# A change to a kernel

A Trainium2 kernel in Tile for eight cores. Each change is traced through the code before it is run; then its result is given, and at the end why.

## The inputs

From the reference program:

~~~python
D_MODEL = 1024
BATCH = 1
SEQ = 2048
DEPTH = 1
MIX_WIDTH = D_MODEL
HGRN_WIDTH = D_MODEL // 2
HGRN_EXPAND = 128
HGRN_HEADS = HGRN_WIDTH // HGRN_EXPAND
HGRN_DV = HGRN_WIDTH // HGRN_HEADS
HGRN_CHUNK = 64
FOX_WIDTH = MIX_WIDTH - HGRN_WIDTH
FOX_HEAD_DIM = 64
FOX_HEADS = FOX_WIDTH // FOX_HEAD_DIM
Q_BLOCK = 128
D_FF = 4 * D_MODEL
NORM_EPS = 1e-6
SPLIT_SIZES = (HGRN_WIDTH, HGRN_WIDTH, HGRN_WIDTH, HGRN_WIDTH,
               FOX_WIDTH, FOX_WIDTH, FOX_WIDTH, FOX_HEADS)
IN_COLS = sum(SPLIT_SIZES)
SPLIT_POINTS = tuple(int(v) for v in np.cumsum(SPLIT_SIZES)[:-1])
kernel_name = "hymba_hgrn2_fox_hybrid"
_drawn_inputs = setup_float32
def setup_float32(seed: int = 0) -> dict:
    key = jax.random.key(0)
    ks = jax.random.split(key, 12)
    f32 = jnp.float32
    x = jax.random.normal(ks[0], (BATCH, SEQ, D_MODEL), f32)
    lower_bounds = 0.1 * jax.random.normal(ks[1], (DEPTH, HGRN_WIDTH), f32)
    norm1_w = 1.0 + 0.02 * jax.random.normal(ks[2], (DEPTH, D_MODEL), f32)
    w_in = jax.random.normal(ks[3], (DEPTH, D_MODEL, IN_COLS), f32) * D_MODEL ** -0.5
    fox_f_bias = jax.random.uniform(ks[4], (DEPTH, FOX_HEADS), f32, minval=0.0, maxval=3.0)
    q_norm_w = 1.0 + 0.02 * jax.random.normal(ks[5], (DEPTH, FOX_HEAD_DIM), f32)
    k_norm_w = 1.0 + 0.02 * jax.random.normal(ks[6], (DEPTH, FOX_HEAD_DIM), f32)
    hgrn_norm_w = 1.0 + 0.02 * jax.random.normal(ks[7], (DEPTH, HGRN_DV), f32)
    w_out = jax.random.normal(ks[8], (DEPTH, MIX_WIDTH, D_MODEL), f32) * MIX_WIDTH ** -0.5
    norm2_w = 1.0 + 0.02 * jax.random.normal(ks[9], (DEPTH, D_MODEL), f32)
    w_up = jax.random.normal(ks[10], (DEPTH, D_MODEL, D_FF), f32) * D_MODEL ** -0.5
    w_down = jax.random.normal(ks[11], (DEPTH, D_FF, D_MODEL), f32) * D_FF ** -0.5
    return {"x": x, "lower_bounds": lower_bounds, "norm1_w": norm1_w, "w_in": w_in,
            "fox_f_bias": fox_f_bias, "q_norm_w": q_norm_w, "k_norm_w": k_norm_w,
            "hgrn_norm_w": hgrn_norm_w, "w_out": w_out, "norm2_w": norm2_w,
            "w_up": w_up, "w_down": w_down}
def setup_float32(seed=0):
    import zlib
    import numpy as np
    out = dict(_drawn_inputs(seed))
    spreads = {}
    factors = {'q_norm_w': 8.0, 'k_norm_w': 8.0, 'hgrn_norm_w': 6.681, 'norm2_w': 3.372}
    for name, (base, spread) in spreads.items():
        noise = np.random.default_rng([zlib.crc32(name.encode()), seed]).standard_normal(out[name].shape)
        drawn = base * np.exp(spread * noise) if base else spread * noise
        out[name] = __import__('jax').numpy.asarray(drawn.astype(out[name].dtype))
    for name, factor in factors.items():
        out[name] = (out[name] * factor).astype(out[name].dtype)
    return out
def setup_inputs():
    return {k: jnp.asarray(v).astype(jnp.bfloat16) for k, v in setup_float32(0).items()}
~~~

## The kernel

This version passes the check below. Parts that the changes do not touch are left out, as marked.

~~~python
import concourse.bass as bass
import concourse.tile as tile
from concourse import mybir
from concourse.masks import make_identity
BF = mybir.dt.bfloat16
F32 = mybir.dt.float32
I32 = mybir.dt.int32
U16 = mybir.dt.uint16
ALU = mybir.AluOpType
ACT = mybir.ActivationFunctionType
AX = mybir.AxisListType
GROUPS = [list(range(8))]
NEG = -1.0e30
KB = 1024
BOOSTS = {'out': -10, 'level': -65, 'hq': 5, 'up': -20, 'const': 65, 'exp3': -70, 'att1': 45, 'head': 70, 'inc': -65, 'att0': 45, 'gate': 10, 'exp2': -65, 'att3': -30, '': -20, 'exp0': 65, 'hf': 25, 'fox': 20, 'exp1': -30, 'hout': 20, 'state': -10}
def input_shard_spec():
    return {"x": (None, ("core_a", "core_b", "hbm"), None)}
class Plan:
    LAT = 0.16
    def __init__(self, start, slots, boosts):
        self.start, self.slots, self.steps, self.boosts, self.tag = start, dict(slots), [], boosts, ""
    def add(self, eng, dur, fn=None, deps=(), take=(), give=(), lat=None, at=0.0, boost=0.0):
        deps = [d for d in (deps if isinstance(deps, (list, tuple)) else [deps]) if d is not None]
        self.steps.append(dict(i=len(self.steps), eng=eng, dur=dur, fn=fn, deps=deps, take=list(take), give=list(give),
                               lat=self.LAT if lat is None else lat, at=at, boost=boost, tag=self.tag))
        return len(self.steps) - 1
    def run(self):
        st = self.steps
        succ = [[] for _ in st]
        for s in st:
            for d in s["deps"]:
                succ[d].append(s["i"])
        for s in reversed(st):
            s["tail"] = s["dur"] + max([st[j]["tail"] + s["lat"] for j in succ[s["i"]]], default=0.0) + s["boost"]
            s["key"] = -s["tail"] - self.boosts.get(s["tag"], 0.0)
        missing = [len(s["deps"]) for s in st]
        ready = [s["at"] for s in st]
        open_ = {s["i"] for s in st if not s["deps"]}
        free = {}
        now, done, events, order = self.start, 0, [], []
        while done < len(st):
            started = True
            while started:
                started = False
                for i in sorted(open_, key=lambda i: st[i]["key"]):
                    s = st[i]
                    if ready[i] > now + 1e-9 or free.get(s["eng"], 0.0) > now + 1e-9:
                        continue
                    if any(self.slots[r] < s["take"].count(r) for r in s["take"]):
# ... lines 50 to 53 left out
                    end = now + s["dur"]
                    if s["eng"] != "-":
                        free[s["eng"]] = end
                    events.append((end, i))
                    order.append((now, s["key"], i))
                    started = True
                    break
            nxt = [e for e, _ in events] + [ready[i] for i in open_ if ready[i] > now + 1e-9]
            assert nxt, "plan is stuck"
            now = max(now, min(nxt))
            for e, i in [ev for ev in events if ev[0] <= now + 1e-9]:
                events.remove((e, i))
# ... lines 66 to 68 left out
                for j in succ[i]:
                    missing[j] -= 1
                    ready[j] = max(ready[j], e + st[i]["lat"])
                    if missing[j] == 0:
                        open_.add(j)
# ... lines 74 to 77 left out
def kernel(tc, ins, outs):
# ... lines 79 to 82 left out
    V, S, T, G, DMA = nc.vector, nc.scalar, nc.tensor, nc.gpsimd, nc.sync
    pid = nc.partition_id()
    def act(out, in_, f, **kw):
        return S.activation(out, in_, f, **kw)
    P = tc.alloc_tile_pool(name="persist", bufs=1)
    W = tc.alloc_tile_pool(name="wts", bufs=1)
    PS = tc.alloc_tile_pool(name="ps", bufs=1, space=bass.MemoryType.PSUM)
    def bank(tag, bufs, dt=F32):
        return PS.tile([128, 512 if dt == F32 else 1024], dt, tag=tag, bufs=bufs, name=tag)
    S.preload_act_table_set("natural_log_exp_and_others")
    warm = P.tile([128, 512], BF, name="warm")
# ... lines 94 to 98 left out
    def wtile(name, off, n=512):
        return W.tile([128, 8, n], BF, name=name, offset=off * KB)
    def wload(t, c0, k0=0, k1=8):
        return DMA.dma_start(out=t[:, k0:k1, :], in_=wsrc[:, k0:k1, c0:c0 + t.shape[2]])
# ... lines 103 to 105 left out
    w1r = P.tile([8, 128], BF, name="w1r")
    DMA.dma_start(out=w1r[:], in_=ins["norm1_w"][0].rearrange("(k p) -> k p", p=128))
    x_sb = P.tile([128, 2, 1024], BF, name="x_sb")
# ... lines 109 to 111 left out
    wload(wq_f, 2048, 2, 4)
    wload(wl_f, 3584)
    fbias = P.tile([128, 8], BF, name="fbias")
    DMA.dma_start(out=fbias[:], in_=ins["fox_f_bias"][0:1, :].to_broadcast([128, 8]))
    wload(wq_f, 2048, 4, 8)
    qnw = P.tile([128, 64], BF, name="qnw")
    knw = P.tile([128, 64], BF, name="knw")
    hnw = P.tile([128, 128], BF, name="hnw")
    DMA.dma_start(out=qnw[:], in_=ins["q_norm_w"][0:1, :].to_broadcast([128, 64]))
    DMA.dma_start(out=knw[:], in_=ins["k_norm_w"][0:1, :].to_broadcast([128, 64]))
    wload(wk_f, 2560)
    ident = P.tile([128, 128], BF, name="ident")
    make_identity(nc, ident[:])
    eps = P.tile([128, 1], F32, name="eps")
    G.memset(eps[:], 1e-6)
    one = P.tile([128, 1], F32, name="one")
    G.memset(one[:], 1.0)
    onesf = P.tile([128, 128], F32, name="onesf")
    G.memset(onesf[:], 1.0)
    tri = P.tile([128, 128], F32, name="tri")
    G.memset(tri[:], 1.0)
    G.affine_select(out=tri[:], in_=tri[:], compare_op=ALU.is_ge, fill=0.0, base=0,
                    pattern=[[1, 128]], channel_multiplier=-1)
    negtab = P.tile([128, 8, 8], F32, name="negtab")
    G.memset(negtab[:], 0.0)
    G.affine_select(out=negtab[:], in_=negtab[:], compare_op=ALU.is_gt, fill=NEG, base=0,
                    pattern=[[1, 8], [-1, 8]], channel_multiplier=0)
    lttab = P.tile([128, 8, 8], F32, name="lttab")
    G.memset(lttab[:], 1.0)
    G.affine_select(out=lttab[:], in_=lttab[:], compare_op=ALU.is_gt, fill=0.0, base=0,
                    pattern=[[1, 8], [-1, 8]], channel_multiplier=0)
    M = tc.alloc_tile_pool(name="reused", bufs=1)
    kT = M.tile([128, 8, 256], BF, name="kT", offset=0)
    q1T = M.tile([128, 8, 256], BF, name="q1T", offset=4 * KB)
    vaug = M.tile([128, 8, 2, 128], BF, name="vaug", offset=8 * KB)
    hT = M.tile([128, 2, 8, 128], BF, name="hT", offset=12 * KB)
    sall = M.tile([128, 8, 524], BF, name="sall", offset=16 * KB)
    K = tc.alloc_tile_pool(name="work", bufs=1)
    tall = K.tile([128, 8, 8], F32, name="tall")
    oall = P.tile([128, 8, 256], BF, name="oall")
    vf = vaug[:].rearrange("p r t c -> p r (t c)")
    qaug = W.tile([128, 2, 8, 128], BF, name="qaug", offset=57 * KB)
    kaug = W.tile([128, 2, 8, 128], BF, name="kaug", offset=61 * KB)
    V.memset(qaug[:, :, :, 64:128], 0.0)
    V.memset(kaug[:, :, :, 64:128], 0.0)
    V.memset(qaug[:, :, :, 67:70], 1.0)
    V.memset(kaug[:, :, :, 64:67], 1.0)
    A = K.tile([128, 8, 128], BF, name="A")
    A10 = K.tile([128, 4, 128], BF, name="A10")
    qqs = [K.tile([128, 1024], BF, name=f"qq{i}") for i in range(2)]
    kks = [K.tile([128, 1024], BF, name=f"kk{i}") for i in range(2)]
    mts = [K.tile([128, 4, 67], BF, name=f"mt{i}") for i in range(2)]
    maskq = P.tile([128, 128], BF, name="maskq")
    G.memset(maskq[:], 0.0)
    G.affine_select(out=maskq[:], in_=maskq[:], compare_op=ALU.is_ge, fill=NEG, base=0,
                    pattern=[[-1, 128]], channel_multiplier=1)
    maskT = P.tile([128, 128], BF, name="maskT")
    G.memset(maskT[:], 0.0)
    G.affine_select(out=maskT[:], in_=maskT[:], compare_op=ALU.is_ge, fill=NEG, base=0,
                    pattern=[[1, 128]], channel_multiplier=-1)
    coll = tc.collective(replica_groups=GROUPS, shared_outs=[kT[:], q1T[:], vaug[:], tall[:], sall[:], oall[0:64]], sems=6)
    cc = coll.__enter__()
    sem_t, sem_q, sem_k, sem_v, sem_s, sem_o = cc.sems
    def gather(dst, src, sem):
        cc.remote_dma_broadcast_einops(dst, src, remote_sem=sem, repeat="R p f -> S p R f")
        cc.wait_inc(sem, 16, acquire=[dst])
    def exchange(dst, src, sem):
        inc = cc.remote_dma_broadcast_einops(dst, src, remote_sem=sem, rearrange="R p S f -> S p R f")
        cc.wait_inc(sem, inc, acquire=[dst])
    w1T = K.tile([128, 8], F32, name="w1T")
    ss1 = K.tile([128, 2], F32, name="ss1")
    rs1 = P.tile([128, 2], F32, name="rs1")
    ng = P.tile([128, 8], F32, name="ng")
    lt = P.tile([128, 8], F32, name="lt")
    zf = K.tile([128, 2, 8], F32, name="zf")
    lff = K.tile([128, 2, 8], F32, name="lff")
    lfa = K.tile([128, 2, 8], F32, name="lfa")
    cl = K.tile([128, 24], F32, name="cl")
    tot = K.tile([128, 8, 8], F32, name="tot")
    off = K.tile([128, 8], F32, name="off")
    qkw = P.tile([128, 64], F32, name="qkw")
    ssf = K.tile([128, 4, 8], F32, name="ssf")
    rsf = K.tile([128, 4, 8], F32, name="rsf")
    qT_h = K.tile([128, 1024], BF, name="qT_h")
    kT_h = K.tile([128, 1024], BF, name="kT_h")
    fT_h = K.tile([128, 1024], BF, name="fT_h")
    v_h = K.tile([128, 2, 512], BF, name="v_h")
    G2 = K.tile([128, 2, 512], BF, name="G2")
    Bc = K.tile([128, 1024], F32, name="Bc")
    rB = K.tile([128, 256], F32, name="rB")
    mx = K.tile([128, 16, 4], F32, name="mx")
    m = K.tile([128, 16], F32, name="m")
    oT = K.tile([64, 2048], BF, name="oT")
    send = K.tile([128, 524], BF, name="send")
    sin = K.tile([128, 512], BF, name="sin")
    qs = K.tile([128, 1024], BF, name="qs")
    mixT = P.tile([128, 4, 256], BF, name="mixT")
    ssh = K.tile([128, 8], F32, name="ssh")
    rsh = K.tile([128, 8], F32, name="rsh")
    w2bc = P.tile([128, 1024], BF, name="w2bc")
    lmask = P.tile([128, 8, 128], U16, name="lmask")
    wo_h = W.tile([128, 4, 1024], BF, name="wo_h", offset=64 * KB)
    wo_f = W.tile([128, 4, 1024], BF, name="wo_f", offset=72 * KB)
    kTf = kT[:].rearrange("p r f -> p (r f)")
    qTf = q1T[:].rearrange("p r f -> p (r f)")
    vtok = vaug[:].rearrange("p r t c -> p (r t) c")
    B4 = Bc[:].rearrange("p (h w) -> p h w", h=4)
    rb2 = rB[:].unsqueeze(1).to_broadcast([128, 2, 256])
    HS = [64, 32, 16, 8, 4, 2, 1, 0]
    pid_v = V.partition_id()
    def f4k():
        return K.tile([128, 1024], F32, name="f4k", tag="f4k", bufs=3)
    def m4k():
        return K.tile([128, 1024], F32, name="m4k", tag="m4k", bufs=3)
    def f2k():
        return K.tile([128, 512], F32, name="f2k", tag="f2k", bufs=4)
    def b2k():
        return K.tile([128, 1024], BF, name="b2k", tag="b2k", bufs=5)
    def bk(dt=F32):
        return bank("bk", 8, dt)
    def heads(ap):
        return ap.rearrange("p (h c) -> p h c", h=8)
    def two(ap):
        return ap.rearrange("p (a f) -> p a f", a=2)
    def blk(ap, w):
        return ap.rearrange("p (n w) -> p n w", w=w)
    def rstd_of(out, ss, n):
        act(out, ss, ACT.Ln, scale=1.0 / n, bias=eps[:])
        act(out, out, ACT.Exp, scale=-0.5)
    def after(late, early, why):
        tc.add_manual_dep(late.ins, early.ins.name,
                          mybir.DependencyInfo(mybir.DependencyClass.Sync, mybir.DependencyReason.DATA), reason=why)
    plan = Plan(11.5, dict(bk=8, f4k=3, m4k=3, f2k=4, b2k=5, pT=4, relu=3), BOOSTS)
    add = plan.add
    R = {}
    def put(key, fn):
        def run():
            R[key] = fn()
        return run
    def seq(*fns):
        def run():
            for f in fns:
                f()
        return run
    inflight = []
    def load(dur, mk, deps=(), prev=[None]):
        def run():
            d = mk()
            if len(inflight) >= 3:
                after(d, inflight[-3], "bounded load queue")
            inflight.append(d)
        prev[0] = add("D", dur, run, deps=list(deps) + [prev[0]], lat=0.0, at=18.4)
        return add("-", 0.0, deps=[prev[0]], lat=1.2)
    def wloads(w, c0):
        return [load(0.8, lambda k=k: wload(w, c0, k, k + 2)) for k in range(0, 8, 2)]
    at_q = [add("-", 0.0, at=14.6, lat=0.0), add("-", 0.0, at=16.6, lat=0.0)]
    at_l = add("-", 0.0, at=15.2, lat=0.0)
    at_k = add("-", 0.0, at=19.4, lat=0.0)
    l_vf = wloads(wv_f, 3072)
    l_fh = wloads(wf_h, 512)
    l_qh = wloads(wq_h, 0)
    plan.tag = "head"
    def t_w1():
        R["pw"] = bk(BF)
        T.transpose(R["pw"][:, 0:8], w1r[:], ident[0:8, 0:8])
    a = add("PE", 0.12, t_w1, take=["bk"], at=11.6)
    w1 = add("V", 0.08, lambda: V.tensor_copy(w1T[:], R["pw"][:, 0:8]), [a], give=["bk"])
    hts = []
    for t in range(2):
        def t_x(t=t):
            R["pt", t], R["pu", t] = bk(BF), bk(BF)
            for k in range(8):
                T.transpose(R["pt" if k < 5 else "pu", t][:, k * 128:(k + 1) * 128], x_sb[:, t, k * 128:(k + 1) * 128], ident[:])
        def h_v(t=t):
            V.tensor_tensor(out=hT[:, t, 0:5], in0=R["pt", t][:, 0:640].rearrange("p (k f) -> p k f", k=5),
                            in1=w1T[:, 0:5].unsqueeze(2).to_broadcast([128, 5, 128]), op=ALU.mult)
        def h_s(t=t):
            for k in range(5, 8):
                act(hT[:, t, k, :], R["pu", t][:, k * 128:(k + 1) * 128], ACT.Copy, scale=w1T[:, k:k + 1])
        a = add("PE", 0.7, t_x, take=["bk", "bk"], at=12.0 + 0.7 * t)
        hts.append([add("V", 0.74, h_v, [a, w1], give=["bk"]), add("S", 0.76, h_s, [a, w1], give=["bk"])])
    sq = []
    for t in range(2):
        sq.append(add("S", 1.04, lambda t=t: act(b2k()[:], x_sb[:, t, :], ACT.Square, accum_out=ss1[:, t:t + 1]), at=11.5 + t))
    rs = add("S", 0.45, lambda: rstd_of(rs1[:], ss1[:], 1024), sq)
    def idx():
        V.tensor_copy(ng[:].unsqueeze(1), negtab[:, bass.ds(pid_v, 1), :])
        V.tensor_copy(lt[:].unsqueeze(1), lttab[:, bass.ds(pid_v, 1), :])
    ix = add("V", 0.15, idx, at=14.0)
    def f_mm():
        R["fl"] = bk()
        for t in range(2):
            for k in range(8):
                T.matmul(R["fl"][:, t * 8:t * 8 + 8], lhsT=hT[:, t, k, :], rhs=wl_f[:, k, :], start=(k == 0), stop=(k == 7))
    def f_z():
        for t in range(2):
            V.scalar_tensor_tensor(out=zf[:, t, :], in0=R["fl"][:, t * 8:t * 8 + 8], scalar=rs1[:, t:t + 1], in1=fbias[:],
                                   op0=ALU.mult, op1=ALU.add)
    def log1p_exp(a, zin):
        act(a, zin, ACT.Abs)
        act(a, a, ACT.Exp, scale=-1.0)
        act(a, a, ACT.Ln, bias=one[:])
    def min_sub(out, zin, a):
        return V.scalar_tensor_tensor(out=out, in0=zin, scalar=0.0, in1=a, op0=ALU.min, op1=ALU.subtract)
    a = add("PE", 1.2, f_mm, hts[0] + hts[1] + [at_l], take=["bk"])
    a = add("V", 0.28, f_z, [a, rs], give=["bk"])
    a = add("S", 0.7, lambda: log1p_exp(lfa[:], zf[:]), [a])
    a = add("V", 0.09, lambda: min_sub(lff[:], zf[:], lfa[:]), [a])
    def c_mm():
        cps = R["cps"] = bk()
        T.matmul(cps[:, 0:8], lhsT=onesf[:], rhs=lff[:, 0, :], start=True, stop=False)
        T.matmul(cps[:, 0:8], lhsT=onesf[:], rhs=lff[:, 1, :], start=False, stop=True)
        T.matmul(cps[:, 8:16], lhsT=tri[:], rhs=lff[:, 0, :], start=True, stop=True)
        T.matmul(cps[:, 16:24], lhsT=onesf[:], rhs=lff[:, 0, :], start=True, stop=False)
        T.matmul(cps[:, 16:24], lhsT=tri[:], rhs=lff[:, 1, :], start=False, stop=True)
    a = add("PE", 1.0, c_mm, [a], take=["bk"])
    clc = add("V", 0.09, lambda: V.tensor_copy(cl[:], R["cps"][:, 0:24]), [a], give=["bk"])
    a = add("G", 0.1, lambda: gather(tall[:], cl[:, 0:8], sem_t), [clc])
    a = add("D", 0.3, None, [a], lat=2.0)
    t_in = a
    def bcast(dur, fn, deps, lat=1.6):
        g = add("G", 0.1, fn, deps, lat=0.5)
        return add("D", dur, None, [g], lat=lat)
    plan.tag = "fox"
    kmsg, qmsg, vmsg = [m4k()[:].bitcast(BF).rearrange("p (s f) -> p s f", s=8) for _ in range(3)]
    add("-", 0.0, take=["m4k"] * 3, at=0.0)
    wk = add("V", 0.14, lambda: V.scalar_tensor_tensor(out=qkw[:], in0=qnw[:], scalar=0.125, in1=knw[:],
                                                      op0=ALU.mult, op1=ALU.mult), at=16.2)
    def proj_half(key, w, t, half):
        if half == 0:
            R[key] = bk()
        for k in range(4 * half, 4 * half + 4):
            T.matmul(R[key][:], lhsT=hT[:, t, k, :], rhs=w[:, k, 0:512], start=(k == 0), stop=(k == 7))
    def tok_proj(key, w, t, deps0, deps1):
        a = add("PE", 1.05, lambda: proj_half(key, w, t, 0), deps0 + hts[t], take=["bk"])
        return add("PE", 1.05, lambda: proj_half(key, w, t, 1), deps1 + [a], lat=0.2)
    def head_norm(key, i, t, dep):
        def sqr():
            R["sq", i] = f2k()
            act(R["sq", i][:], R[key][:], ACT.Square, scale=rs1[:, t:t + 1])
        a = add("S", 0.57, sqr, [dep, rs], take=["f2k"])
        a = add("V", 0.6, lambda: V.tensor_reduce(out=ssf[:, i, :], in_=heads(R["sq", i][:]), axis=AX.X, op=ALU.add),
                [a], give=["f2k"])
        a = add("S", 0.45, lambda: rstd_of(rsf[:, i, :], ssf[:, i, :], 64), [a])
        return add("V", 0.13, lambda: V.tensor_scalar(rsf[:, i, :], rsf[:, i, :], rs1[:, t:t + 1], None, op0=ALU.mult), [a])
    def rbc(i):
        return rsf[:, i, :].unsqueeze(2).to_broadcast([128, 8, 64])
    def aug_T(aug, key):
        def run():
            R[key] = bk(BF)
            for h in range(8):
                T.transpose(R[key][:, h * 128:(h + 1) * 128], aug[:, key[1], h, :], ident[:])
        return run
    def msg(dst, key, eng):
        return lambda: eng(dst[:, :, key[1] * 128:(key[1] + 1) * 128], heads(R[key][:]))
    qms = []
# ... lines 368 to 370 left out
        def q_s(t=t):
            R["qt", t] = f2k()
            V.tensor_tensor(out=heads(R["qt", t][:]), in0=heads(R["qp", t][:]), in1=rbc(t), op=ALU.mult)
# ... lines 374 to 383 left out
        kas.append(add("V", 0.6, lambda t=t: V.tensor_tensor(out=kaug[:, t, :, 0:64], in0=heads(R["kp", t][:]),
                                                            in1=rbc(2 + t), op=ALU.mult), [a], give=["bk"]))
    cv = cl[:, 8:24].rearrange("p (t h) -> p t h", t=2)
    def split3(dep, dst, src, shape, nm, sign=-1.0, at_end=None):
        r = {}
        def start():
            r["r"] = K.tile(shape, F32, name=nm, bufs=2)
            V.tensor_scalar(r["r"][:], src, sign, None, op0=ALU.mult)
        a = add("V", 0.08, start, dep)
        for i in range(3):
            a = add("V", 0.08, lambda i=i: V.tensor_copy(dst[i], r["r"][:]), [a])
            if i < 2:
                a = add("V", 0.08, lambda i=i: V.tensor_tensor(out=r["r"][:], in0=r["r"][:], in1=dst[i], op=ALU.subtract), [a])
        return a
    a = add("V", 0.14, lambda: V.tensor_tensor(out=tot[:], in0=tall[:], in1=lt[:].unsqueeze(2).to_broadcast([128, 8, 8]),
                                              op=ALU.mult), [t_in, ix])
    a = add("V", 0.14, lambda: V.tensor_reduce(out=off[:], in_=tot[:].rearrange("p r h -> p h r"), axis=AX.X, op=ALU.add), [a])
    a = add("V", 0.09, lambda: V.tensor_tensor(out=cv, in0=cv, in1=off[:].unsqueeze(1).to_broadcast([128, 2, 8]), op=ALU.add), [a])
# ... lines 402 to 405 left out
        kms.append(add("V", 0.6, msg(kmsg, ("kT", t), V.tensor_copy), [a], give=["bk"]))
# ... lines 407 to 415 left out
    v_in = bcast(1.46, lambda: exchange(vf, vmsg, sem_v), vms + [von])
# ... lines 417 to 426 left out
    for nm, tl, d in [("mt0", mts[0], 0.26), ("mt1", mts[1], 0.26), ("qq0", qqs[0], 0.9), ("kk0", kks[0], 0.9),
                      ("qq1", qqs[1], 0.9), ("kk1", kks[1], 0.9), ("A", A, 0.9)]:
        zeros[nm] = add("G", d, lambda tl=tl: G.memset(tl[:], 0.0), at=16.0)
    def lm0():
        R["ios"], R["iot"] = [b2k()[:].bitcast(I32)[:, 0:128] for _ in range(2)]
        G.iota(R["ios"], pattern=[[0, 128]], base=0, channel_multiplier=1)
        G.iota(R["iot"], pattern=[[1, 128]], base=0, channel_multiplier=0)
    def lm1():
        R["xr"], R["xm"] = b2k()[:].bitcast(I32)[:, 0:128], f2k()[:, 0:128]
        V.tensor_tensor(out=R["xr"], in0=R["ios"], in1=R["iot"], op=ALU.bitwise_xor)
        V.tensor_copy(R["xm"], R["xr"])
    def lm3():
        for i, H in enumerate(HS):
            V.tensor_scalar(lmask[:, i, :], R["xm"], float(max(2 * H, 1)), None, op0=ALU.is_lt)
# ... lines 441 to 447 left out
    for t in range(2):
        def mk_dg(t=t):
            R["dg", t] = K.tile([128, 128], F32, name="dg", bufs=2)
            G.tensor_scalar(R["dg", t][:], ident[:], rs1[:, t:t + 1], None, op0=ALU.mult)
        dgs.append(add("G", 0.57, mk_dg, [rs]))
    def rb_mm():
        R["rps"] = bk()
        for t in range(2):
            T.matmul(R["rps"][:, t * 128:(t + 1) * 128], lhsT=onesf[:], rhs=R["dg", t][:], start=True, stop=True)
    a = add("PE", 0.43, rb_mm, dgs, take=["bk"])
    rbr = add("S", 0.28, lambda: S.copy(rB[:], R["rps"][:, 0:256]), [a], give=["bk"])
    def projT_unit(key, w, hp, hh):
        if hh == 0:
            R[key] = bk()
        c0 = (hp * 2 + hh) * 128
        for k in range(8):
            T.matmul(R[key][:, hh * 256:(hh + 1) * 256], lhsT=w[:, k, c0:c0 + 128],
                     rhs=hT[:, :, k, :], start=(k == 0), stop=(k == 7))
    def proj_T(key, w, hp, deps):
        a = add("PE", 1.05, lambda: projT_unit(key, w, hp, 0), deps + hts[0] + hts[1], take=["bk"])
        return add("PE", 1.05, lambda: projT_unit(key, w, hp, 1), [a])
    def f4s():
        R["z"], R["lf"], R["za"] = f4k(), f4k(), f4k()
# ... lines 471 to 475 left out
        a = add("V", 0.6, lambda hp=hp, sl=sl: V.tensor_tensor(out=two(R["z"][:, sl]), in0=two(R["fp", hp][:]), in1=rb2, op=ALU.mult),
                [a, rbr, f4], give=["bk"])
# ... lines 478 to 483 left out
            scans.append(add("V", 0.58, lambda hl=hl: V.tensor_tensor_scan(
                out=Bc[:, hl], data0=R["lf"][:, hl], data1=R["lf"][:, hl], initial=0.0, op0=ALU.add, op1=ALU.bypass), [lfd]))
# ... lines 486 to 493 left out
        qts.append(add("V", 0.6, lambda hp=hp: V.scalar_tensor_tensor(
            out=two(qT_h[:, hp * 512:(hp + 1) * 512]), in0=two(R["hq", hp][:]), scalar=128.0 ** -0.5, in1=rb2,
            op0=ALU.mult, op1=ALU.mult), [a, rbr], give=["bk"]))
# ... lines 497 to 502 left out
    def st_dif():
        R["sd"] = m4k()
        G.tensor_tensor(out=R["sd"][:].rearrange("p (h w) -> p h w", h=4), in0=B4[:, :, 255:256].to_broadcast([128, 4, 256]),
                        in1=B4, op=ALU.subtract)
    def st_exp():
        R["ke"] = b2k()
        act(R["ke"][:], R["sd"][:], ACT.Exp)
    def st_T():
        R["kep"] = bk(BF)
        for c in range(8):
            T.transpose(R["kep"][:, c * 128:(c + 1) * 128], R["ke"][:, c * 128:(c + 1) * 128], ident[:])
    def st_tok():
        R["ktok"] = b2k()
        S.copy(R["ktok"][:], R["kep"][:])
    def st_mm():
        R["sl"] = bk()
        for h in range(4):
            for t in range(2):
                c = (h * 2 + t) * 128
                T.matmul(R["sl"][:, h * 128:(h + 1) * 128], lhsT=R["ktok"][:, c:c + 128], rhs=v_h[:, t, h * 128:(h + 1) * 128],
                         start=(t == 0), stop=(t == 1))
    a = add("G", 1.85, st_dif, scans, take=["m4k"])
    a = add("S", 0.95, st_exp, [a], take=["b2k"], give=["m4k"])
    a = add("V", 0.6, lambda: V.tensor_tensor(out=R["ke"][:], in0=R["ke"][:], in1=kT_h[:], op=ALU.mult), [a] + kts)
# ... lines 527 to 533 left out
    def lv_dif(H):
        R["d", H] = m4k()
        Bv, dv = blk(Bc[:], 2 * H), blk(R["d", H][:], 2 * H)
        G.tensor_tensor(out=dv, in0=Bv, in1=Bv[:, :, H - 1:H].to_broadcast([128, 512 // H, 2 * H]), op=ALU.subtract)
    def lv_exp(H):
        R["E", H] = b2k()
        Ev, dv = blk(R["E", H][:], 2 * H), blk(R["d", H][:], 2 * H)
        act(Ev[:, :, 0:H], dv[:, :, 0:H], ACT.Exp, scale=-1.0)
        act(Ev[:, :, H:2 * H], dv[:, :, H:2 * H], ACT.Exp)
    def lv_qq(H, qq):
        W2 = 2 * H
        Ev = blk(R["E", H][:], W2)
        V.tensor_tensor(out=blk(qq[:], W2)[:, :, H:W2], in0=Ev[:, :, H:W2], in1=blk(qT_h[:], W2)[:, :, H:W2], op=ALU.mult)
    def lv_kk(H, kk):
        W2 = 2 * H
        Ev = blk(R["E", H][:], W2)
        G.tensor_tensor(out=blk(kk[:], W2)[:, :, 0:H], in0=Ev[:, :, 0:H], in1=blk(kT_h[:], W2)[:, :, 0:H], op=ALU.mult)
    def lv_mm(H, qq, kk):
        ps = R["l", H] = bk()
        if H == 128:
            for h in range(4):
                T.matmul(ps[:, h * 128:(h + 1) * 128], lhsT=kk[:, h * 256:h * 256 + 128],
                         rhs=qq[:, h * 256 + 128:h * 256 + 256], start=True, stop=True)
        else:
            for b in range(8):
                c = b * 128
                T.matmul(ps[:, b * 64:(b + 1) * 64], lhsT=kk[:, c:c + 128],
                         rhs=blk(qq[:, c:c + 128], 2 * H)[:, :, H:2 * H], start=True, stop=True)
# ... lines 562 to 595 left out
    a = add("V", 0.6, lambda: V.tensor_tensor(out=blk(qq[:], 2)[:, :, 1:2], in0=blk(fT_h[:], 2)[:, :, 1:2],
                                             in1=blk(qT_h[:], 2)[:, :, 1:2], op=ALU.mult), qts + fts + [last_mm[1]])
# ... lines 598 to 600 left out
    for half in range(2):
        def dg_mm(half=half):
            R["dm", half] = bk()
            for b in range(4):
                c = (half * 4 + b) * 128
                T.matmul(R["dm", half][:, b * 128:(b + 1) * 128], lhsT=kT_h[:, c:c + 128], rhs=qT_h[:, c:c + 128],
                         start=True, stop=True)
        a = add("PE", 0.27, dg_mm, kts + qts, take=["bk"])
        diag.append(add("V", 0.6, lambda half=half: V.copy_predicated(
            out=A[:, half * 4:half * 4 + 4, :], mask=lmask[:, 7:8, :].to_broadcast([128, 4, 128]),
            data=R["dm", half][:].rearrange("p (a b) -> p a b", a=4)), [a, p], give=["bk"]))
    plan.tag = "gate"
    def g_tiles():
        R["g"], R["sg"], R["sa"] = f4k(), f4k(), f4k()
    gt = add("-", 0.0, g_tiles, scans + kts + fts, take=["f4k"] * 3)
    gev = []
    for t in range(2):
        a = tok_proj(("hg", t), wg_h, t, l_gh[:2], l_gh[2:])
        gev.append(add("S", 0.57, lambda t=t: act(R["g"][:, t * 512:(t + 1) * 512], R["hg", t][:], ACT.Copy,
                                                  scale=rs1[:, t:t + 1]), [a, gt], give=["bk"]))
    a = add("S", 0.95, lambda: act(R["sa"][:], R["g"][:], ACT.Abs), gev)
    a = add("S", 0.95, lambda: act(R["sa"][:], R["sa"][:], ACT.Exp, scale=-1.0), [a])
    a = add("S", 1.04, lambda: act(R["sa"][:], R["sa"][:], ACT.Ln, bias=one[:]), [a])
    a = add("V", 1.14, lambda: min_sub(R["sg"][:], R["g"][:], R["sa"][:]), [a])
    a = add("S", 0.95, lambda: act(R["sg"][:], R["sg"][:], ACT.Exp), [a])
    a = add("G", 2.1, lambda: G.tensor_tensor(out=R["sg"][:], in0=R["sg"][:], in1=R["g"][:], op=ALU.mult), [a])
    g2 = add("G", 2.1, lambda: G.tensor_tensor(out=G2[:].rearrange("p t (h v) -> p (t h) v", h=4),
                                              in0=R["sg"][:].rearrange("p (a v) -> p a v", v=128),
                                              in1=hnw[:].unsqueeze(1).to_broadcast([128, 8, 128]), op=ALU.mult),
             [a, l_hn], give=["f4k"] * 3)
    plan.tag = "inc"
    Bt = K.tile([128, 4, 8], F32, name="Bt")
    Px = K.tile([128, 4, 9], F32, name="Px")
    Pr = K.tile([128, 4], F32, name="Pr")
    Lw = K.tile([128, 8, 4], F32, name="Lw")
    def x_pre():
        V.memset(Px[:, :, 0:1], 0.0)
        V.tensor_reduce(out=Bt[:], in_=sall[:, :, 512:524].rearrange("p r (i h) -> p h r i", i=3), axis=AX.X, op=ALU.add)
        for h in range(4):
            V.tensor_tensor_scan(out=Px[:, h, 1:9], data0=Bt[:, h, :], data1=Bt[:, h, :], initial=0.0,
                                 op0=ALU.add, op1=ALU.bypass)
        V.tensor_copy(Pr[:].unsqueeze(2), Px[:, :, bass.ds(pid_v, 1)])
        V.tensor_tensor(out=Lw[:], in0=Pr[:].unsqueeze(1).to_broadcast([128, 8, 4]),
                        in1=Px[:, :, 1:9].rearrange("p h r -> p r h"), op=ALU.subtract)
        V.tensor_scalar(Lw[:], Lw[:], 0.0, None, op0=ALU.min)
        V.tensor_tensor(out=Lw[:], in0=Lw[:], in1=ng[:].unsqueeze(2).to_broadcast([128, 8, 4]), op=ALU.add)
    a = add("V", 1.6, x_pre, [s_in, ix])
    lw = add("S", 0.12, lambda: act(Lw[:], Lw[:], ACT.Exp), [a])
    sc = []
    for j in range(7):
        def scale_j(j=j):
            sj = sall[:, j, 0:512].rearrange("p (h v) -> p h v", h=4)
            G.tensor_tensor(out=sj, in0=sj, in1=Lw[:, j, :].unsqueeze(2).to_broadcast([128, 4, 128]), op=ALU.mult)
        sc.append(add("G", 1.0, scale_j, [lw]))
    def sum_mm():
        R["sps"] = bk()
        for j in range(7):
            T.matmul(R["sps"][:], lhsT=ident[:], rhs=sall[:, j, 0:512], start=(j == 0), stop=(j == 6))
    a = add("PE", 1.84, sum_mm, sc, take=["bk"])
    sin_r = add("S", 0.48, lambda: S.copy(sin[:], R["sps"][:]), [a], give=["bk"])
    a = add("S", 0.95, lambda: act(qs[:], Bc[:], ACT.Exp), scans)
    qs_r = add("V", 0.6, lambda: V.tensor_tensor(out=qs[:], in0=qs[:], in1=qT_h[:], op=ALU.mult), [a] + qts)
    plan.tag = "hout"
    mix_r = []
    for t in range(2):
        def o_mm(t=t):
            ops = R["ho", t] = bk()
            for h in range(4):
                o = ops[:, h * 128:(h + 1) * 128]
                vs = slice(h * 128, (h + 1) * 128)
                T.matmul(o, lhsT=A[:, h * 2 + t, :], rhs=v_h[:, t, vs], start=True, stop=False)
                if t == 1:
                    T.matmul(o, lhsT=A10[:, h, :], rhs=v_h[:, 0, vs], start=False, stop=False)
                T.matmul(o, lhsT=qs[:, h * 256 + t * 128:h * 256 + (t + 1) * 128], rhs=sin[:, vs], start=False, stop=True)
        def o_sq(t=t):
            R["os", t] = f2k()
            act(R["os", t][:], R["ho", t][:], ACT.Square)
        def o_y(t=t):
            R["y", t] = b2k()
            for h in range(4):
                V.scalar_tensor_tensor(out=R["y", t][:, h * 128:(h + 1) * 128], in0=R["ho", t][:, h * 128:(h + 1) * 128],
                                       scalar=rsh[:, t * 4 + h:t * 4 + h + 1], in1=G2[:, t, h * 128:(h + 1) * 128],
                                       op0=ALU.mult, op1=ALU.mult)
        def o_T(t=t):
            R["oT", t] = bk(BF)
            for h in range(4):
                T.transpose(R["oT", t][:, h * 128:(h + 1) * 128], R["y", t][:, h * 128:(h + 1) * 128], ident[:])
        a = add("PE", 0.6 + 0.3 * t, o_mm, diag + vhs + [A10d, sin_r, qs_r], take=["bk"])
        b = add("S", 0.57, o_sq, [a], take=["f2k"])
        b = add("V", 0.6, lambda t=t: V.tensor_reduce(out=ssh[:, t * 4:t * 4 + 4], in_=R["os", t][:].rearrange("p (h c) -> p h c", h=4),
                                                     axis=AX.X, op=ALU.add), [b], give=["f2k"])
        b = add("S", 0.45, lambda t=t: rstd_of(rsh[:, t * 4:t * 4 + 4], ssh[:, t * 4:t * 4 + 4], 128), [b])
        b = add("V", 1.05, o_y, [b, g2], take=["b2k"], give=["bk"])
        b = add("PE", 0.27, o_T, [b], take=["bk"], give=["b2k"])
        mix_r.append(add("S", 0.48, lambda t=t: S.copy(mixT[:, :, t * 128:(t + 1) * 128],
                                                             R["oT", t][:, 0:512].rearrange("p (h f) -> p h f", h=4)), [b], give=["bk"]))
    plan.tag = "att"
    rows, splits, kvq = {}, {}, [q_in, k_in]
    for g in range(4):
        plan.tag = f"att{g}"
        reds = []
        for qi in range(4 * g, 4 * g + 4):
            for b in range(g + 1):
                n = min(512, (qi + 1) * 128 - b * 512)
                def m_mm(qi=qi, b=b, n=n):
                    ps = R["m", qi, b] = bk()
                    dg = b == qi // 4
                    T.matmul(ps[:, 0:n], lhsT=qTf[:, qi * 128:(qi + 1) * 128], rhs=kTf[:, b * 512:b * 512 + n],
                             start=True, stop=not dg)
                    if dg:
                        T.matmul(ps[:, n - 128:n], lhsT=ident[:], rhs=maskq[:], start=False, stop=True)
                a = add("PE", n / 1950 + (0.07 if b == g else 0), m_mm, kvq, take=["bk"], lat=0.2)
                reds.append(add("V", n * 0.00104 + 0.065, lambda qi=qi, b=b, n=n: V.tensor_reduce(
                    out=mx[:, qi, b:b + 1], in_=R["m", qi, b][:, 0:n], axis=AX.X, op=ALU.max), [a], give=["bk"]))
        gs = slice(4 * g, 4 * g + 4)
        src = mx[:, 0:4, 0]
        if g > 0:
            reds = [add("V", 0.09, lambda g=g, gs=gs: V.tensor_reduce(out=m[:, gs], in_=mx[:, gs, 0:g + 1], axis=AX.X, op=ALU.max), reds)]
            src = m[:, gs]
        mt = mts[g % 2]
        sp = split3(reds + [zeros[f"mt{g % 2}"], rows.get(g - 2)], [mt[:, :, 64 + i] for i in range(3)], src, [128, 4], "spm")
        def r_T(g=g, mt=mt):
            R["rw", g] = bk(BF)
            for jj in range(4):
                T.transpose(R["rw", g][0:67, jj * 128:(jj + 1) * 128], mt[:, jj, :], ident[:])
        rows[g] = add("PE", 0.27, r_T, [sp], take=["bk"])
        splits[g] = add("V", 0.33, lambda g=g: V.tensor_copy(qTf[64:67, g * 512:(g + 1) * 512], R["rw", g][64:67, 0:512]),
                        [rows[g]], give=["bk"])
    norms, prev_pv = [], None
    plan.tag = "exp"
    for g in range(4):
        plan.tag = f"exp{g}"
        ex = []
        for j in range(4 * g + 4):
            o0 = max(0, j * 128 - g * 512)
            def e_mm(g=g, j=j, o0=o0):
                ps = R["e", g, j] = bk()
                dg = j >= 4 * g
                T.matmul(ps[:, o0:512], lhsT=kTf[:, j * 128:(j + 1) * 128], rhs=qTf[:, g * 512 + o0:(g + 1) * 512],
                         start=True, stop=not dg)
                if dg:
                    T.matmul(ps[:, o0:o0 + 128], lhsT=ident[:], rhs=maskT[:], start=False, stop=True)
            def e_ex(g=g, j=j, o0=o0):
                R["p", g, j] = K.tile([128, 512], BF, name="pT", bufs=4)
                act(R["p", g, j][:, o0:512], R["e", g, j][:, o0:512], ACT.Exp)
            def e_pv(g=g, j=j, o0=o0):
                if j == 0:
                    R["o", g] = bk()
                T.matmul(R["o", g][:, o0:512], lhsT=vtok[:, j, :], rhs=R["p", g, j][:, o0:512],
                         start=(j == 0), stop=(j == 4 * g + 3))
            w = 512 - o0
            a = add("PE", w / 1950 + (0.07 if j >= 4 * g else 0), e_mm, [splits[g]] + ex[-3:-2], take=["bk"], lat=0.2)
            a = add("S", w * 0.00093 + 0.095, e_ex, [a], take=["pT"], give=["bk"])
            ex.append(a)
            prev_pv = add("PE", w / 1950, e_pv, [a, v_in, prev_pv], take=["bk"] if j == 0 else [], give=["pT"], lat=0.2)
        def o_den(g=g):
            R["rd", g] = f2k()
            act(R["rd", g][0:64, :], R["o", g][64:128, :], ACT.Ln)
            act(R["rd", g][0:64, :], R["rd", g][0:64, :], ACT.Exp, scale=-1.0)
        a = add("S", 1.2, o_den, [prev_pv], take=["f2k"])
        norms.append(add("V", 0.6, lambda g=g: V.tensor_tensor(out=oT[:, g * 512:(g + 1) * 512], in0=R["o", g][0:64, :],
                                                              in1=R["rd", g][0:64, :], op=ALU.mult), [a], give=["f2k", "bk"]))
    plan.tag = "out"
    def odd_heads():
        R["odd"] = V.tensor_copy(oall[64:128, 0::2, :], oall[0:64, 1::2, :])
    a = bcast(0.73, lambda: exchange(oall[0:64], oT[:].rearrange("p (s f) -> p s f", s=8), sem_o), norms)
    odd_r = add("V", 0.6, odd_heads, [a])
    wps, wph = {}, {}
    for t in range(2):
        for half in range(2):
            def w_mm(t=t, half=half):
                wps[t, half] = bk()
                for h in range(4):
                    T.matmul(wps[t, half][:], lhsT=mixT[:, h, t * 128:(t + 1) * 128], rhs=wo_h[:, h, half * 512:(half + 1) * 512],
                             start=(h == 0), stop=False)
            wph[t, half] = add("PE", 1.05, w_mm, [mix_r[t]] + l_oh, take=["bk"])
    wu = [W.tile([128, 8, 1024], BF, name=f"wu{c}", offset=c * 16 * KB) for c in range(4)]
    users = [qms + kms, vms + [scans[-1]], vhs + qts, gev]
    l_wu = []
    for c in range(4):
        for k in range(8):
            l = load(0.8, lambda c=c, k=k: DMA.dma_start(out=wu[c][:, k, :],
                                                         in_=w_up[0, k * 128:(k + 1) * 128, c * 1024:(c + 1) * 1024]), users[c])
        l_wu.append(l)
    x2 = M.tile([128, 2, 1024], F32, name="x2", offset=0)
    h2T = M.tile([128, 8, 256], BF, name="h2T", offset=8 * KB)
    u2T = W.tile([128, 32, 256], BF, name="u2T", offset=64 * KB)
    ss2 = P.tile([128, 2], F32, name="ss2")
    rs2 = P.tile([128, 2], F32, name="rs2")
    h2r = [[], []]
    for t in range(2):
        tl = slice(t * 128, (t + 1) * 128)
        x2r = []
        for half in range(2):
            hs = slice(half * 512, (half + 1) * 512)
            def f_mm(t=t, half=half, tl=tl, hs=hs):
                for r in range(4):
                    T.matmul(wps[t, half][:], lhsT=oall[:, 2 * r, tl], rhs=wo_f[:, r, hs], start=False, stop=(r == 3))
            def h2_mul(t=t, half=half, hs=hs):
                R["h2", t, half] = b2k()
                V.tensor_tensor(out=R["h2", t, half][:, 0:512], in0=x2[:, t, hs], in1=w2bc[:, hs], op=ALU.mult)
            def h2_T(t=t, half=half):
                R["hp", t, half] = bk(BF)
                for k in range(4):
                    T.transpose(R["hp", t, half][:, k * 128:(k + 1) * 128], R["h2", t, half][:, k * 128:(k + 1) * 128], ident[:])
            def h2_put(t=t, half=half, tl=tl):
                eng = S.copy if half == 0 else V.tensor_copy
                eng(h2T[:, 4 * half:4 * half + 4, tl], R["hp", t, half][:, 0:512].rearrange("p (k f) -> p k f", k=4))
            a = add("PE", 1.05, f_mm, [odd_r, wph[t, half]])
            a = add("V", 0.6, lambda t=t, half=half, hs=hs: V.tensor_tensor(out=x2[:, t, hs], in0=wps[t, half][:],
                                                                          in1=x_sb[:, t, hs], op=ALU.add), [a], give=["bk"])
            x2r.append(a)
            a = add("V", 0.6, h2_mul, [a], take=["b2k"])
            a = add("PE", 0.27, h2_T, [a], take=["bk"], give=["b2k"])
            h2r[t].append(add("S" if half == 0 else "V", 0.48 if half == 0 else 0.35, h2_put, [a], give=["bk"]))
        def x2_sq(t=t):
            act(b2k()[:], x2[:, t, :], ACT.Square, accum_out=ss2[:, t:t + 1])
        def x2_rs(t=t):
            act(rs2[:, t:t + 1], ss2[:, t:t + 1], ACT.Ln, scale=1.0 / 1024, bias=eps[:])
            act(rs2[:, t:t + 1], rs2[:, t:t + 1], ACT.Exp, scale=-1.0)
        plan.tag = "late"
        a = add("S", 1.04, x2_sq, x2r, take=["b2k"], give=["b2k"])
        add("S", 0.45, x2_rs, [a])
        plan.tag = "out"
    plan.tag = "up"
    prev = []
    def up(f0, nf, tl, deps, n):
        w = tl.stop - tl.start
        key = "u", f0, tl.start
        split = max(1, nf // 2)
        def u_mm(lo, hi):
            if lo == 0:
                R[key] = bk()
            for a in range(lo, hi):
                f = f0 + a
                for k in range(8):
                    T.matmul(R[key][:, a * w:(a + 1) * w], lhsT=wu[f // 8][:, k, (f % 8) * 128:(f % 8 + 1) * 128],
                             rhs=h2T[:, k, tl], start=(k == 0), stop=(k == 7))
        def u_relu():
            R["r", key] = M.tile([128, 512], BF, name="relu", bufs=3, offset=16 * KB)
            act(R["r", key][:], R[key][:], ACT.Relu)
        def u_sq():
            V.tensor_tensor(out=u2T[:, f0:f0 + nf, tl], in0=R["r", key][:].rearrange("p (a f) -> p a f", a=nf),
                            in1=R[key][:].rearrange("p (a f) -> p a f", a=nf), op=ALU.mult)
        a = add("PE", 1.05, lambda: u_mm(0, split), deps + [l_wu[(f0 + nf - 1) // 8]] + prev, take=["bk"], lat=0.0)
        a = add("PE", 1.05, lambda: u_mm(split, nf), [a], lat=0.2)
        prev[:] = [a]
        a = add("S", 0.48, u_relu, [a], take=["relu"])
# ... lines 849 to 854 left out
    ET = mybir.EngineType
    order = tc.manual_schedule(engines={ET.PE, ET.Pool, ET.DVE, ET.Activation, ET.SP})
    order.__enter__()
    plan.run()
    odd = R["odd"]
    coll.__exit__(None, None, None)
    order.__exit__(None, None, None)
    K.release()
    L = tc.alloc_tile_pool(name="late", bufs=1, reuse_waits="tile")
    wd = []
    for c in range(4):
        wt = L.tile([128, 8, 1024], BF, name=f"wd{c}", offset=c * 16 * KB)
        d = DMA.dma_start(out=wt[:], in_=w_down[0, c * 1024:(c + 1) * 1024, :].rearrange("(k p) c -> p k c", p=128))
        after(d, odd, "attention output first")
        wd.append(wt)
    fin = M.tile([128, 2048], BF, name="fin", offset=12 * KB)
    pieces = [(0, 0, 512), (0, 512, 512), (1, 0, 512), (1, 512, 256), (1, 768, 128), (1, 896, 128)]
    fbase = [0, 8, 16, 24, 28, 30]
    falls = [W.tile([128, 8, n], BF, name=f"fall{i}", offset=fbase[i] * KB) for i, (t, c0, n) in enumerate(pieces)]
    outv = out_d[0].rearrange("(r t p) d -> p r t d", r=8, t=2)
    with tc.collective(replica_groups=GROUPS, shared_outs=[f[:] for f in falls], sems=len(pieces)) as cc:
        for i, (t, c0, n) in enumerate(pieces):
            ps = bank("bk", 8)
# ... lines 878 to 881 left out
            V.scalar_tensor_tensor(out=fs, in0=ps[:, 0:n], scalar=rs2[:, t:t + 1], in1=x2[:, t, c0:c0 + n],
                                   op0=ALU.mult, op1=ALU.add)
            cc.remote_dma_broadcast_einops(falls[i][:], fs, remote_sem=cc.sems[i], repeat="R p f -> S p R f")
        for i in range(len(pieces)):
            cc.wait_inc(cc.sems[i], 16, acquire=[falls[i][:]])
    for i, (t, c0, n) in enumerate(pieces):
        DMA.dma_start(out=outv[:, :, t, c0:c0 + n], in_=falls[i][:])
# ... lines 889 to 894 left out
~~~

## The check

Each version is built for the chip and then run in the instruction-level simulator with its race detector on. The run must end, and the outputs must be finite and agree with the reference within bounds. A version can fail by a data race, a semaphore race, a deadlock, NaN or inf, wrong values, a read of memory that it has not written, or a refusal by the build. The simulator fills memory that was never written with NaN and refuses most reads of bytes that still belong to an earlier tile. Tile gives a tile its slot at its first write; tiles of one tag take their slots in the order in which the code first writes them, while other ready work may be reordered; a deadlock over slots is found when the kernel is built. The race detector takes semaphore waits and drains, with what follows from them, as order. Queue order serves between TensorE's matmuls and transposes, except in the row-tile case below; on another engine it does not order a compute instruction's write after an earlier compute instruction's read, whatever the distance. It also counts as data races, when nothing orders them, two engines on one PSUM bank and 32-partition quadrant, reads included; two matmuls from different row tiles of one tiling mode into one bank and quadrant; and two Pool instructions in which different Q7 cores both read or both write the same 16 partitions, the cores being counted from each operand's start partition. A wait on an engine's compute instruction covers its earlier compute instructions. Most reads of SBUF or PSUM bytes last written under another tensor's name are refused, padding included.

## Change 1, to the kernel above

~~~diff
--- before.py
+++ after.py
@@ -148,7 +148,8 @@
     sall = M.tile([128, 8, 524], BF, name="sall", offset=16 * KB)
     K = tc.alloc_tile_pool(name="work", bufs=1)
     tall = K.tile([128, 8, 8], F32, name="tall")
-    oall = P.tile([128, 8, 256], BF, name="oall")
+    oall = P.tile([128, 8, 2, 64], BF, name="oall")
+    oTm = P.tile([128, 2, 4, 128], BF, name="oTm")
     vf = vaug[:].rearrange("p r t c -> p r (t c)")
     qaug = W.tile([128, 2, 8, 128], BF, name="qaug", offset=57 * KB)
     kaug = W.tile([128, 2, 8, 128], BF, name="kaug", offset=61 * KB)
@@ -169,7 +170,7 @@
     G.memset(maskT[:], 0.0)
     G.affine_select(out=maskT[:], in_=maskT[:], compare_op=ALU.is_ge, fill=NEG, base=0,
                     pattern=[[1, 128]], channel_multiplier=-1)
-    coll = tc.collective(replica_groups=GROUPS, shared_outs=[kT[:], q1T[:], vaug[:], tall[:], sall[:], oall[0:64]], sems=6)
+    coll = tc.collective(replica_groups=GROUPS, shared_outs=[kT[:], q1T[:], vaug[:], tall[:], sall[:], oall[:]], sems=6)
     cc = coll.__enter__()
     sem_t, sem_q, sem_k, sem_v, sem_s, sem_o = cc.sems
     def gather(dst, src, sem):
@@ -201,7 +202,8 @@
     rB = K.tile([128, 256], F32, name="rB")
     mx = K.tile([128, 16, 4], F32, name="mx")
     m = K.tile([128, 16], F32, name="m")
-    oT = K.tile([64, 2048], BF, name="oT")
+    osb = K.tile([128, 16, 64], BF, name="osb")
+    rden = K.tile([128, 16], F32, name="rden")
     send = K.tile([128, 524], BF, name="send")
     sin = K.tile([128, 512], BF, name="sin")
     qs = K.tile([128, 1024], BF, name="qs")
@@ -743,28 +745,37 @@
             def e_ex(g=g, j=j, o0=o0):
                 R["p", g, j] = K.tile([128, 512], BF, name="pT", bufs=4)
                 act(R["p", g, j][:, o0:512], R["e", g, j][:, o0:512], ACT.Exp)
-            def e_pv(g=g, j=j, o0=o0):
+            def e_pv(g=g, j=j):
                 if j == 0:
                     R["o", g] = bk()
-                T.matmul(R["o", g][:, o0:512], lhsT=vtok[:, j, :], rhs=R["p", g, j][:, o0:512],
-                         start=(j == 0), stop=(j == 4 * g + 3))
+                for i in range(max(0, j - 4 * g), 4):
+                    T.matmul(R["o", g][:, i * 65:(i + 1) * 65], lhsT=R["p", g, j][:, i * 128:(i + 1) * 128],
+                             rhs=vtok[:, j, 0:65], start=(j == 0), stop=(j == 4 * g + i))
             w = 512 - o0
             a = add("PE", w / 1950 + (0.07 if j >= 4 * g else 0), e_mm, [splits[g]] + ex[-3:-2], take=["bk"], lat=0.2)
             a = add("S", w * 0.00093 + 0.095, e_ex, [a], take=["pT"], give=["bk"])
             ex.append(a)
-            prev_pv = add("PE", w / 1950, e_pv, [a, v_in, prev_pv], take=["bk"] if j == 0 else [], give=["pT"], lat=0.2)
-        def o_den(g=g):
-            R["rd", g] = f2k()
-            act(R["rd", g][0:64, :], R["o", g][64:128, :], ACT.Ln)
-            act(R["rd", g][0:64, :], R["rd", g][0:64, :], ACT.Exp, scale=-1.0)
-        a = add("S", 1.2, o_den, [prev_pv], take=["f2k"])
-        norms.append(add("V", 0.6, lambda g=g: V.tensor_tensor(out=oT[:, g * 512:(g + 1) * 512], in0=R["o", g][0:64, :],
-                                                              in1=R["rd", g][0:64, :], op=ALU.mult), [a], give=["f2k", "bk"]))
+            prev_pv = add("PE", w / 3800, e_pv, [a, v_in, prev_pv], take=["bk"] if j == 0 else [], give=["pT"], lat=0.2)
+        def o_nrm(g=g):
+            o = R["o", g][:, 0:260].rearrange("p (i c) -> p i c", i=4)
+            rd = rden[:, 4 * g:4 * g + 4].unsqueeze(2)
+            V.reciprocal(rd, o[:, :, 64:65])
+            V.tensor_tensor(out=osb[:, 4 * g:4 * g + 4, :], in0=o[:, :, 0:64], in1=rd.to_broadcast([128, 4, 64]), op=ALU.mult)
+        norms.append(add("V", 0.42, o_nrm, [prev_pv], give=["bk"]))
     plan.tag = "out"
-    def odd_heads():
-        R["odd"] = V.tensor_copy(oall[64:128, 0::2, :], oall[0:64, 1::2, :])
-    a = bcast(0.73, lambda: exchange(oall[0:64], oT[:].rearrange("p (s f) -> p s f", s=8), sem_o), norms)
-    odd_r = add("V", 0.6, odd_heads, [a])
+    a = bcast(0.73, lambda: exchange(oall[:].rearrange("p r t c -> p r (t c)"),
+                                     osb[:].rearrange("p (s t) c -> p s (t c)", s=8), sem_o), norms)
+    oT_r = []
+    for t in range(2):
+        def oo_T(t=t):
+            R["ox", t] = bk(BF)
+            for r in range(4):
+                T.transpose(R["ox", t][:, r * 128:(r + 1) * 128], oall[:, 2 * r:2 * r + 2, t, :], ident[:])
+        def oo_put(t=t):
+            eng = V.tensor_copy if t == 0 else S.copy
+            R["odd"] = eng(oTm[:, t], R["ox", t][:, 0:512].rearrange("p (r f) -> p r f", r=4))
+        b = add("PE", 0.27, oo_T, [a], take=["bk"])
+        oT_r.append(add("V" if t == 0 else "S", 0.33 if t == 0 else 0.48, oo_put, [b], give=["bk"]))
     wps, wph = {}, {}
     for t in range(2):
         for half in range(2):
@@ -795,7 +806,7 @@
             hs = slice(half * 512, (half + 1) * 512)
             def f_mm(t=t, half=half, tl=tl, hs=hs):
                 for r in range(4):
-                    T.matmul(wps[t, half][:], lhsT=oall[:, 2 * r, tl], rhs=wo_f[:, r, hs], start=False, stop=(r == 3))
+                    T.matmul(wps[t, half][:], lhsT=oTm[:, t, r, :], rhs=wo_f[:, r, hs], start=False, stop=(r == 3))
             def h2_mul(t=t, half=half, hs=hs):
                 R["h2", t, half] = b2k()
                 V.tensor_tensor(out=R["h2", t, half][:, 0:512], in0=x2[:, t, hs], in1=w2bc[:, hs], op=ALU.mult)
@@ -806,7 +817,7 @@
             def h2_put(t=t, half=half, tl=tl):
                 eng = S.copy if half == 0 else V.tensor_copy
                 eng(h2T[:, 4 * half:4 * half + 4, tl], R["hp", t, half][:, 0:512].rearrange("p (k f) -> p k f", k=4))
-            a = add("PE", 1.05, f_mm, [odd_r, wph[t, half]])
+            a = add("PE", 1.05, f_mm, [oT_r[t], wph[t, half]])
             a = add("V", 0.6, lambda t=t, half=half, hs=hs: V.tensor_tensor(out=x2[:, t, hs], in0=wps[t, half][:],
                                                                           in1=x_sb[:, t, hs], op=ALU.add), [a], give=["bk"])
             x2r.append(a)
~~~

### Trace

1. The diff, hunk by hunk.
- `oall` goes from [128, 8, 256] to [128, 8, 2, 64] BF. A new persistent tile `oTm` [128, 2, 4, 128] BF appears.
- The shared output of the collective goes from `oall[0:64]` to `oall[:]`.
- `oT` [64, 2048] BF is replaced by `osb` [128, 16, 64] BF and `rden` [128, 16] F32.
- `e_pv` swaps its operands: the stationary operand is a 128-column piece of `pT` and the moving one is `vtok[:, j, 0:65]`. Up to four outputs of 65 columns go into one bank of tag `bk`.
- `o_den` on ScalarE and its `f2k` slot go away. `o_nrm` on VectorE comes in.
- The exchange sends `osb`. `odd_heads` is replaced by eight transposes and two copies into `oTm`.
- The final `f_mm` reads `oTm` and depends on `oT_r[t]`.

2. Space. Per partition, `oall` falls from 4096 to 2048 bytes and `oTm` adds 2048. `oT` took 4096, while `osb` takes 2048 and `rden` 64. The sum does not grow.

3. Exchange layout. `osb[:, 4g+i, :]` holds query block qi = 4g+i with tokens on partitions. The source view `p (s t) c -> p s (t c)` with s=8 gives [128, 8, 128], so s=0 gets blocks 0 and 1, and s=7 gets blocks 14 and 15. The destination `oall` viewed as `p r (t c)` is also [128, 8, 128]. With `R p S f -> S p R f`, core s receives from each head r its two token blocks. `shared_outs` now names all 128 partitions, which the exchange writes. All 16 blocks are written by the four `o_nrm` calls in `norms`, on which the send depends. This closes.

4. Rebuilding the mix operand. For t and r, `oall[:, 2 * r:2 * r + 2, t, :]` is [128 tokens, 2 heads, 64]. Dim 0 is the partition and the free steps are 128 and 64 elements within one row, so no partition is reached from a later dim. Its transpose puts head 2r on partitions 0–63 and head 2r+1 on 64–127, the arrangement the removed `odd_heads` made with `oall[64:128, 0::2]`. Four bf16 transposes fill columns 0–511 of one bank. A bf16 transpose overwrites and never accumulates, so their flag effects do not matter. The copies go to `oTm[:, t]` as [128, 4, 128], and `lhsT=oTm[:, t, r, :]` is written by `oo_put` before `f_mm` through `oT_r[t]`. `R["odd"]` holds whichever copy is issued last, and it is an instruction either way. This closes.

5. Slots. `wps` holds four banks until `x2`, and `ox` takes at most two more, each freed by its copy; eight exist. The `f2k` take and give vanish together with `o_den`. In `o_nrm` the bank of `R["o", g]` is given back after both VectorE reads. No cycle of waits shows.

6. Reads of `pT`. For j in the diagonal group, `e_ex` writes columns o0:512 with o0 = (j-4g)·128, and `e_pv` starts at i = j-4g, so column i·128 is at or above o0. For j below 4g, all 512 are written. No unwritten byte is read. The result for column 64 is the sum of probabilities, provided the ones of `vaug` begin at column 64. The old `R["o", g][64:128, :]` used columns 64–127 as denominators, which agrees with that; the line writing them is left out.

7. Legality of `o_nrm`. `V.reciprocal(rd, o[:, :, 64:65])` reads one PSUM operand with fp32 alignment and writes SBUF. The product has one PSUM input and one SBUF input. Output of the four pieces ends at column 260 of 512, inside one bank. All quadrants match at partition 0. This closes.

8. Accumulation in `e_pv`. The lines are `for i in range(max(0, j - 4 * g), 4):` and `start=(j == 0), stop=(j == 4 * g + i)`. Question: do four groups open at once in one bank keep their partial sums? The output of i covers columns 65i to 65i+64, on all 128 partitions.
- g=0, j=0: i=0 with start clears the bank's written bits and sets 0–64. i=1 with start clears the whole bank again and sets 65–129. i=2 does the same for 130–194, and i=3 for 195–259. After this only 195–259 have the bit set; the data of the other columns is still there.
- g=0, j=1: i=1 without start meets clear bits, so it overwrites 65–129 and sets them. The contribution of key block 0 to query block 1 is gone. i=2 is overwritten likewise. i=3 adds properly.
- g=0, j=2: i=2 and i=3 add. j=3: i=3 adds. Block 0 (i=0) has only j=0 and is right.
- g=1, j=1: i=0, 1, 2 overwrite, so query blocks 4, 5 and 6 lose key block 0. g=3 loses it for blocks 12, 13 and 14.
The Trainium skill's page on PSUM states that a first matmul clears the bits of the whole 2 KiB bank in the quadrants written, and that a second open group in the same bank makes the first group's next matmul overwrite, with no error raised. TensorE writes land in issue order, so this happens on every schedule. The other multi-group banks (`c_mm`, `st_mm`, `o_mm` among them) finish one group before the next starts, and do not interleave. The suspicion stands.

9. Size of the loss. With `q_norm_w` and `k_norm_w` near 8, `qkw` is near 0.125·64 = 8. A dot product of two normalized 64-vectors has a spread of about 8, so scores spread by about 64. The subtracted row maximum still includes key block 0.
Take query token 128, the first row of block 1. Within block 1 only key 128 passes `maskT`; the other keys give exp of about -1e30, which is 0. After the loss its denominator is exp(s_self − max) alone. For a head with a forget bias near 3 the mean log decay is a little under 0.1 per token, so the maximum over 129 keys is commonly above 100, while s_self is centred on 0 with spread 64. A gap above about 92 is beyond what bf16 `pT` can hold, and the entry becomes 0.
Rows just after 128 have few surviving keys and behave alike. With eight heads and several such rows, a zero denominator is very likely.

10. What follows from a zero. `V.reciprocal` of 0 gives inf in `rden`, and the numerator columns are sums of 0·v = 0, and 0·inf is NaN. Where the denominator does not vanish, the values are finite but still wrong, since block 0 often holds the row's maximum for query blocks 1 and 2.

11. Weighing. The layout, exchange, transposes and slots close. The interleaved groups with `start=(j == 0)` fail on every schedule, without any race. By the values alone, a zero denominator gives inf from the reciprocal and NaN after it; plain wrong values are the alternative if no denominator reaches 0. The forecast is NaN or inf.

Verdict before the run: it produces NaN or inf (chance of passing: 3 in 100).

### Result

The version was refused by the build.

~~~text
AssertionError: matmul: the stationary operand (lhsT) lowers to [[1024, 128], [128, 2], [1, 64]], which must be a [K, M] pattern with exactly one free dimension (got 3 dims including the partition dim); slice or rearrange lhsT so its free dims merge (the compiler back end: "RHS AP can only have one free dimension")
~~~

## Why change 1 failed

Another version passed the same check. Against the failing version:

~~~diff
--- before.py
+++ after.py
@@ -148,7 +148,7 @@
     sall = M.tile([128, 8, 524], BF, name="sall", offset=16 * KB)
     K = tc.alloc_tile_pool(name="work", bufs=1)
     tall = K.tile([128, 8, 8], F32, name="tall")
-    oall = P.tile([128, 8, 2, 64], BF, name="oall")
+    oall = P.tile([128, 2, 8, 64], BF, name="oall")
     oTm = P.tile([128, 2, 4, 128], BF, name="oTm")
     vf = vaug[:].rearrange("p r t c -> p r (t c)")
     qaug = W.tile([128, 2, 8, 128], BF, name="qaug", offset=57 * KB)
@@ -176,8 +176,8 @@
     def gather(dst, src, sem):
         cc.remote_dma_broadcast_einops(dst, src, remote_sem=sem, repeat="R p f -> S p R f")
         cc.wait_inc(sem, 16, acquire=[dst])
-    def exchange(dst, src, sem):
-        inc = cc.remote_dma_broadcast_einops(dst, src, remote_sem=sem, rearrange="R p S f -> S p R f")
+    def exchange(dst, src, sem, how="R p S f -> S p R f"):
+        inc = cc.remote_dma_broadcast_einops(dst, src, remote_sem=sem, rearrange=how)
         cc.wait_inc(sem, inc, acquire=[dst])
     w1T = K.tile([128, 8], F32, name="w1T")
     ss1 = K.tile([128, 2], F32, name="ss1")
@@ -750,7 +750,7 @@
                     R["o", g] = bk()
                 for i in range(max(0, j - 4 * g), 4):
                     T.matmul(R["o", g][:, i * 65:(i + 1) * 65], lhsT=R["p", g, j][:, i * 128:(i + 1) * 128],
-                             rhs=vtok[:, j, 0:65], start=(j == 0), stop=(j == 4 * g + i))
+                             rhs=vtok[:, j, 0:65], start=(j == 0 and i == 0), stop=(j == 4 * g + 3))
             w = 512 - o0
             a = add("PE", w / 1950 + (0.07 if j >= 4 * g else 0), e_mm, [splits[g]] + ex[-3:-2], take=["bk"], lat=0.2)
             a = add("S", w * 0.00093 + 0.095, e_ex, [a], take=["pT"], give=["bk"])
@@ -763,14 +763,14 @@
             V.tensor_tensor(out=osb[:, 4 * g:4 * g + 4, :], in0=o[:, :, 0:64], in1=rd.to_broadcast([128, 4, 64]), op=ALU.mult)
         norms.append(add("V", 0.42, o_nrm, [prev_pv], give=["bk"]))
     plan.tag = "out"
-    a = bcast(0.73, lambda: exchange(oall[:].rearrange("p r t c -> p r (t c)"),
-                                     osb[:].rearrange("p (s t) c -> p s (t c)", s=8), sem_o), norms)
+    a = bcast(0.73, lambda: exchange(oall[:], osb[:].rearrange("p (s t) c -> p s t c", s=8), sem_o,
+                                     "R p S t c -> S p t R c"), norms)
     oT_r = []
     for t in range(2):
         def oo_T(t=t):
             R["ox", t] = bk(BF)
             for r in range(4):
-                T.transpose(R["ox", t][:, r * 128:(r + 1) * 128], oall[:, 2 * r:2 * r + 2, t, :], ident[:])
+                T.transpose(R["ox", t][:, r * 128:(r + 1) * 128], oall[:, t, 2 * r:2 * r + 2, :].rearrange("p r c -> p (r c)"), ident[:])
         def oo_put(t=t):
             eng = V.tensor_copy if t == 0 else S.copy
             R["odd"] = eng(oTm[:, t], R["ox", t][:, 0:512].rearrange("p (r f) -> p r f", r=4))
~~~

The message names a stationary operand lowered to `[[1024, 128], [128, 2], [1, 64]]`. That is the new transpose input `oall[:, 2 * r:2 * r + 2, t, :]` in `oo_T`. The tile is `oall` [128, 8, 2, 64], so a partition row is 8·2·64 = 1024 elements. A step in the head index is 2·64 = 128, with count 2 after the slice. The last dim has step 1, count 64. Fixing `t` leaves a gap: head 2r ends 64 elements after its start, while head 2r+1 starts 128 after it. The two free dims cannot merge into one run of 128, and the builder's matmul check accepts exactly one free dim for lhsT. A transpose goes through that check with its data as lhsT. The rule comes from the message.

The repair stores `oall` as [128, 2, 8, 64]. With `t` outside, the head step is 64 and `oall[:, t, 2 * r:2 * r + 2, :]` merges to [1, 128]. The exchange pattern `R p S t c -> S p t R c` delivers that order. This cures the operand, since the data really become contiguous.

The repair also changes `start=(j == 0)` to `start=(j == 0 and i == 0)`, which mends a separate fault that would show only in a run, and this version never ran.

On a chip. The build refuses this version, so no program exists and nothing reaches a chip.

The trace in hindsight. Step 4 went wrong. It wrote of `oall[:, 2 * r:2 * r + 2, t, :]` that "the free steps are 128 and 64 elements within one row" and judged that operand's legality by the partition rule alone. The second step is 1, with 64 its count. It assumed that a two-level free pattern may be a stationary operand. The printed shape already gave step 128 against a run of 64, and every other printed transpose input merges to one free run. Step 7, on legality, was headed for `o_nrm`, and no step asked of the new lhsT whether its free dims merge into one.

Step 8's finding stands by the PSUM page: `start=(j == 0)` for every `i` clears the earlier groups' bits, and the passing version lacks this fault. Its effect was not run. Steps 9 and 10, the NaN estimate, are also not run, and the build check comes before them. Step 11 repeated step 4's error by counting the transposes as closed, and so ranked a run-time fault first though a refusal precedes any run.

To carry over. When a transpose or matmul gets a new lhsT slice that fixes a middle index, write its steps and counts and check that the free dims merge into one before looking for run-time faults.
